# A change to a kernel

A Trainium2 kernel in Tile for eight cores. Each change is traced through the code before it is run; then its result is given, and at the end why.

## The inputs

From the reference program:

~~~python
D_MODEL = 2048
BATCH = 1
SEQ = 256
DEPTH = 1
DN_HEAD_DIM = 128
DN_HEADS = (D_MODEL // 2) // DN_HEAD_DIM
DN_WIDTH = DN_HEADS * DN_HEAD_DIM
CONV_WIDTH = 4
CHUNK = 64
POOL_WINDOWS = (2, 4, 8, 16)
POOL_GROUPS = len(POOL_WINDOWS)
POOL_WIDTH = D_MODEL - DN_WIDTH
POOL_GROUP_DIM = POOL_WIDTH // POOL_GROUPS
MIX_WIDTH = DN_WIDTH + POOL_WIDTH
IN_COLS = 4 * DN_WIDTH + 2 * DN_HEADS + POOL_WIDTH
N_EXPERTS = 16
N_GROUPS = 4
EXPERTS_PER_GROUP = N_EXPERTS // N_GROUPS
TOP_K = 2
D_EXPERT = 1024
DISPATCH_BLOCK = 128
PLE_DIM = 256
ALPHA = (2.0 * DEPTH) ** 0.25
BETA_INIT = (8.0 * DEPTH) ** -0.25
LN_EPS = 1e-5
RMS_EPS = 1e-6
kernel_name = "hybrid_deltanet_pool_groupmoe_deepnorm"
_drawn_inputs = setup_float32
def setup_float32(seed: int = 0) -> dict:
    key = jax.random.key(0)
    ks = jax.random.split(key, 24)
    f32 = jnp.float32
    nrm = lambda k, shape: jax.random.normal(k, shape, f32)
    dt = jnp.exp(jax.random.uniform(ks[5], (DEPTH, DN_HEADS), f32, math.log(1e-3), math.log(1e-1)))
    return {
        "x": nrm(ks[0], (BATCH, SEQ, D_MODEL)),
        "p": nrm(ks[1], (DEPTH, BATCH, SEQ, PLE_DIM)),
        "w_in": nrm(ks[2], (DEPTH, D_MODEL, IN_COLS)) * D_MODEL ** -0.5,
        "conv_w": nrm(ks[3], (DEPTH, CONV_WIDTH, 3 * DN_WIDTH)) * CONV_WIDTH ** -0.5,
        "a_log": jnp.log(jax.random.uniform(ks[4], (DEPTH, DN_HEADS), f32, 1.0, 16.0)),
        "dt_bias": dt + jnp.log(-jnp.expm1(-dt)),
        "dn_norm_w": 1.0 + 0.02 * nrm(ks[6], (DEPTH, DN_HEAD_DIM)),
        "pool_w": nrm(ks[7], (DEPTH, POOL_GROUPS, POOL_GROUP_DIM, POOL_GROUP_DIM)) * POOL_GROUP_DIM ** -0.5,
        "pool_scale": 1.0 + 0.1 * nrm(ks[8], (DEPTH, POOL_WIDTH)),
        "w_out": nrm(ks[9], (DEPTH, MIX_WIDTH, D_MODEL)) * (MIX_WIDTH ** -0.5 * BETA_INIT),
        "ln1_g": 1.0 + 0.02 * nrm(ks[10], (DEPTH, D_MODEL)),
        "ln1_b": 0.02 * nrm(ks[11], (DEPTH, D_MODEL)),
        "w_router": nrm(ks[12], (D_MODEL, N_EXPERTS)) * D_MODEL ** -0.5,
        "b_router": 0.01 * nrm(ks[13], (N_EXPERTS,)),
        "w_e_gate": nrm(ks[14], (DEPTH, N_EXPERTS, D_MODEL, D_EXPERT)) * D_MODEL ** -0.5,
        "w_e_up": nrm(ks[15], (DEPTH, N_EXPERTS, D_MODEL, D_EXPERT)) * D_MODEL ** -0.5,
        "w_e_down": nrm(ks[16], (DEPTH, N_EXPERTS, D_EXPERT, D_MODEL)) * (D_EXPERT ** -0.5 * BETA_INIT),
        "ln2_g": 1.0 + 0.02 * nrm(ks[17], (DEPTH, D_MODEL)),
        "ln2_b": 0.02 * nrm(ks[18], (DEPTH, D_MODEL)),
        "w_ple_proj": nrm(ks[19], (DEPTH, PLE_DIM, D_MODEL)) * (PLE_DIM ** -0.5 * BETA_INIT),
        "w_ple_gate": nrm(ks[20], (DEPTH, D_MODEL, D_MODEL)) * D_MODEL ** -0.5,
    }
def setup_float32(seed=0):
    import zlib
    import numpy as np
    out = dict(_drawn_inputs(seed))
    spreads = {}
    factors = {'dn_norm_w': 3.555, 'ln2_g': 2.948, 'ln2_b': 2.963}
    for name, (base, spread) in spreads.items():
        noise = np.random.default_rng([zlib.crc32(name.encode()), seed]).standard_normal(out[name].shape)
        drawn = base * np.exp(spread * noise) if base else spread * noise
        out[name] = __import__('jax').numpy.asarray(drawn.astype(out[name].dtype))
    for name, factor in factors.items():
        out[name] = (out[name] * factor).astype(out[name].dtype)
    return out
def setup_inputs():
    return {k: jnp.asarray(v).astype(jnp.bfloat16) for k, v in setup_float32(0).items()}
~~~

## The kernel

This version passes the check below. Parts that the changes do not touch are left out, as marked.

~~~python
import math
import ml_dtypes
import numpy as np
import concourse.bass as bass
import concourse.tile as tile
from concourse import mybir
from concourse.kernels.custom_comms.mesh import tile_mesh_allgather_device
BF = mybir.dt.bfloat16
F32 = mybir.dt.float32
F16 = mybir.dt.float16
I32 = mybir.dt.int32
ALU = mybir.AluOpType
ACT = mybir.ActivationFunctionType
AX = mybir.AxisListType
GROUP = [list(range(8))]
ALPHA = 2.0 ** 0.25
CORES = ("core_a", "core_b", "hbm")
WIN = 64
RING = 14
DEPTH = 4
DBG = None
def input_shard_spec():
# ... lines 23 to 55 left out
def kernel(tc, ins, outs):
# ... lines 57 to 61 left out
    SYNC = mybir.DependencyInfo(mybir.DependencyClass.Sync, mybir.DependencyReason.DATA)
    chain = []
    def wload(o, i):
        ins_ = nc.sync.dma_start(out=o, in_=i)
        if len(chain) >= DEPTH:
            tc.add_manual_dep(ins_.ins, chain[-DEPTH].ins.name, SYNC, reason="limit queued loads")
        chain.append(ins_)
        return ins_
    def dbg(name, ap):
        if DBG is not None:
            DBG(nc, name, ap)
    V, S, G, T = nc.vector, nc.scalar, nc.gpsimd, nc.tensor
    def allgather(o, i, pat):
        tile_mesh_allgather_device(tc, o, i, pat, replica_groups=GROUP)
    cpool_cm = tc.sbuf_pool(name="const", bufs=1)
    wpool_cm = tc.sbuf_pool(name="gu", bufs=1)
    ppool_cm = tc.psum_pool(name="psum", bufs=1)
    with cpool_cm as cp, wpool_cm as wp, ppool_cm as pp:
        def psum(name, shape=(128, 512), dt=F32):
            return pp.tile(list(shape), dt, name=name, tag="ps", bufs=4)
        def ctile(shape, dt, name, tag=None):
            return cp.tile(list(shape), dt, name=name, tag=tag or name)
        apool_cm = tc.sbuf_pool(name="pa", bufs=1)
        with apool_cm as ap_:
            def at(shape, dt, name, tag=None, bufs=1):
                return ap_.tile(list(shape), dt, name=name, tag=tag or name, bufs=bufs)
# ... lines 88 to 104 left out
            def load_head(t):
                for q in range(2):
                    wload(wq4[t][:, 8 * q:8 * q + 8], w_in[:, 8 * q:8 * q + 8, bass.ds(pid * 128 + t * 1024, 128)])
# ... lines 108 to 131 left out
            ones_f = ctile([128, 128], F32, "ones_f")
# ... lines 133 to 146 left out
            for i in range(4):
                t_ = pp.tile([128, 2, 256], F32, name=f"gu_ps{i}")
# ... lines 149 to 171 left out
            lnsl = ctile([128, 4, 256], BF, "lnsl")
# ... lines 173 to 179 left out
            def load_gu(e):
                t_ = wp.tile([128, 2, 16, 128], BF, name=f"guw{e}", tag="guw", bufs=RING)
                for k, nm in enumerate(("w_e_gate", "w_e_up")):
                    for q in range(2):
                        wload(t_[:, k, 8 * q:8 * q + 8].rearrange("p (j t) c -> p j t c", t=2),
                              ins[nm][0, e].rearrange("(j p t) c -> p j t c", j=8, t=2)[:, 4 * q:4 * q + 4])
                guw.append(t_)
            for e in range(RING):
                load_gu(e)
            def warm(n, bank=2):
                for i in range(n):
                    T.matmul(gu_ps[(bank + i) % 4 if n == 8 else bank][:].rearrange("p a b -> p (a b)"), lhsT=wz[:, 0:128], rhs=wz[:], start=True, stop=True)
# ... lines 192 to 211 left out
            PJ = [gu_ps[3][:, 0], gu_ps[0][:, 0], gu_ps[1][:, 0], gu_ps[0][:, 1]]
            PU = [gu_ps[2][:, 0], gu_ps[3][:, 1]]
            def projmm(t, c):
                mm(PJ[t], wq4[t][:, c, :], xT[:, c // 2, c % 2, :], c == 0, c == 15)
            def sigmoid(i, nm, shape=(128, 256)):
                s_ = at(list(shape), F32, nm)
                S.activation(out=s_[:], in_=i, func=ACT.Exp, scale=-1.0)
                S.activation(out=s_[:], in_=s_[:], func=ACT.Ln, bias=1.0)
                S.activation(out=s_[:], in_=s_[:], func=ACT.Exp, scale=-1.0)
                return s_
            CV = {}
            def conv(t):
                y = at([128, 256], F32, f"cv{t}")
                S.mul(out=y[:], in_=PJ[t], mul=cwT[:, 4 * t + 3:4 * t + 4])
                for d in (1, 2, 3):
                    V.scalar_tensor_tensor(out=y[:, d:256], in0=PJ[t][:, 0:256 - d], scalar=cwT[:, 4 * t + 3 - d:4 * t + 4 - d], in1=y[:, d:256], op0=ALU.mult, op1=ALU.add)
                CV[t] = (y, sigmoid(y[:], f"sg{t}"))
            def l2a(t):
                conv(t)
                y, sg = CV[t]
                V.tensor_mul(out=y[:], in0=y[:], in1=sg[:])
                sq = at([128, 256], BF, f"sq{t}")
                V.tensor_mul(out=sq[:], in0=y[:], in1=y[:])
                CV[t] = (y, sg, sq)
            def l2b(t, o):
                y, sg, sq = CV[t]
                pss = psum("pss", (128, 256))
                mm(pss[:], ones_b[:], sq[:], True, True)
                S.activation(out=sg[:], in_=pss[:], func=ACT.Ln, bias=eps6[:, 0:1])
                if t == 0:
                    S.activation(out=sg[:], in_=sg[:], func=ACT.Exp, scale=-0.5, bias=eps6[:, 1:2])
                else:
                    S.activation(out=sg[:], in_=sg[:], func=ACT.Exp, scale=-0.5)
                V.tensor_mul(out=o, in0=y[:], in1=sg[:])
# ... lines 246 to 252 left out
            zs = at([128, 256], F32, "zs")
            u = at([128, 2, 256], F16, "u")
            dT = at([128, 2, 256], F16, "dT")
            y1 = at([128, 2, 256], F16, "y1")
            evp = at([128, 8, 256], F16, "evp", tag="wq2")
            F = []
            def fill(n):
                for _ in range(min(n, len(F))):
                    F.pop(0)()
            def f_v():
                conv(2)
                V.tensor_mul(out=vT[:], in0=CV[2][0][:], in1=CV[2][1][:])
            def f_q():
                l2b(0, qT)
                V.tensor_mul(out=qd1[:], in0=qT[:, 128:256], in1=egB[:])
            def f_aq():
                paq = psum("paq", (128, 2, 128))
                for h in range(2):
                    mm(paq[:, h], kT[:, h * 128:(h + 1) * 128], qT[:, h * 128:(h + 1) * 128], True, True)
                V.tensor_mul(out=aq[:], in0=paq[:], in1=dec[:])
            def umm(h, c):
                mm(PU[h], xT[:, c // 2, c % 2, h * 128:(h + 1) * 128], wu[:, c, :], c == 0, c == 15)
                if c == 15:
                    S.copy(out=u[:, h], in_=PU[h])
            def f_tk():
                ptk = psum("ptk", (128, 4, 128), F16)
                for h in range(2):
                    T.transpose(ptk[:, h], kT[:, h * 128:(h + 1) * 128], id16[:])
                    T.transpose(ptk[:, 2 + h], vT[:, h * 128:(h + 1) * 128], id16[:])
                V.tensor_scalar(out=kdec0[:], in0=ptk[:, 0], scalar1=dec[:, 0, 127:128], scalar2=None, op0=ALU.mult)
                V.tensor_copy(out=vt[:], in_=ptk[:, 2:4])
            def f_z():
                sgz = sigmoid(PJ[3], "sgz")
                V.scalar_tensor_tensor(out=zs[:], in0=PJ[3], scalar=nwf[:, 0:1], in1=sgz[:], op0=ALU.mult, op1=ALU.mult)
            def f_pd():
                pd = psum("pd", (128, 2, 256))
                for k in range(2):
                    mm(pd[:, k, :], u[:, 0, k * 128:(k + 1) * 128], mtab[:, 0, :], True, False)
                    mm(pd[:, k, 128:256], u[:, 1, k * 128:(k + 1) * 128], mtab[:, 1, 128:256], False, True)
                S.copy(out=dT[:], in_=pd[:])
            def f_yp():
                pyp = psum("pyp", (128, 256))
                for k in range(2):
                    mm(pyp[:], pw[:, k], dT[:, k], k == 0, k == 1)
                V.tensor_scalar(out=y1[:, 1], in0=pyp[:], scalar1=nwf[:, 1:2], scalar2=None, op0=ALU.mult)
                allgather(evp[:], y1[:, 1], "R p f -> S p R f")
            def later(f, *args):
                F.append(lambda: f(*args))
            for c in range(16):
                later(projmm, 2, c)
            later(f_v)
            later(f_q)
            for c in range(16):
                later(umm, 0, c)
            later(f_aq)
            for c in range(16):
                later(umm, 1, c)
            later(f_tk)
            for c in range(8):
                later(projmm, 3, c)
            later(f_pd)
            for c in range(8, 16):
                later(projmm, 3, c)
            later(f_z)
            later(f_yp)
            pba = psum("pba", (128, 2, 16))
            for h in range(2):
                for c in range(16):
                    T.matmul(pba[:, h, :], lhsT=xT[:, c // 2, c % 2, h * 128:(h + 1) * 128], rhs=wba[:, c, :], start=(c == 0), stop=(c == 15))
            for c in range(16):
                projmm(1, c)
            ba_all = at([128, 2, 2, 8], F32, "ba_all")
            V.tensor_copy(out=ba_all[:].rearrange("p h a e -> p h (a e)"), in_=pba[:])
            ba = at([128, 2, 2], F32, "ba")
            V.tensor_copy(out=ba[:].unsqueeze(3), in_=ba_all[:, :, :, bass.ds(pid, 1)])
            beta = sigmoid(ba[:, :, 0], "beta", (128, 2))
            ya = at([128, 6, 2], F32, "ya")
            V.tensor_scalar(out=ya[:, 0], in0=ba[:, :, 1], scalar1=dtf[:, 1:2], scalar2=None, op0=ALU.add)
# ... lines 331 to 335 left out
            S.activation(out=ea[:], in_=dtf[:, 0:1], func=ACT.Exp)
            gg = at([128, 2], F32, "gg")
            V.tensor_scalar(out=gg[:], in0=ya[:, 3], scalar1=ea[:, 0:1], scalar2=-1.0, op0=ALU.mult, op1=ALU.mult)
            gbc = at([128, 2, 128], F32, "gbc")
            for h in range(2):
                V.tensor_scalar(out=gbc[:, h], in0=ones_f[:], scalar1=gg[:, h:h + 1], scalar2=None, op0=ALU.mult)
            pgam = psum("pgam", (128, 2))
            T.matmul(pgam[:], lhsT=uinclf[:], rhs=gg[:], start=True, stop=True)
            pgb = psum("pgb", (128, 2, 128))
            for h in range(2):
                T.matmul(pgb[:, h], lhsT=gbc[:, h], rhs=uinclf[:], start=True, stop=True)
            gam = at([128, 2], F32, "gam")
            V.tensor_copy(out=gam[:], in_=pgam[:])
            dec = at([128, 2, 128], F32, "dec")
            for h in range(2):
                V.scalar_tensor_tensor(out=dec[:, h], in0=pgb[:, h], scalar=gam[:, h:h + 1], in1=mneg[:], op0=ALU.subtract, op1=ALU.add)
            S.activation(out=dec[:], in_=dec[:], func=ACT.Exp)
            egB = at([128, 128], F32, "egB")
            S.activation(out=egB[:], in_=pgb[:, 1], func=ACT.Exp)
            neg1 = at([128, 1], F32, "neg1")
            S.activation(out=neg1[:], in_=gam[:, 1:2], func=ACT.Exp)
            V.tensor_scalar(out=neg1[:], in0=neg1[:], scalar1=-1.0, scalar2=None, op0=ALU.mult)
            l2a(1)
            for c in range(16):
                projmm(0, c)
            l2b(1, kT)
            l2a(0)
            pkk = psum("pkk", (128, 2, 128))
            for h in range(2):
                ks = kT[:, h * 128:(h + 1) * 128]
                T.matmul(pkk[:, h], lhsT=ks, rhs=ks, start=True, stop=True)
            fill(10)
            BT = at([128, 2, 128], BF, "BT")
            for h in range(2):
                V.scalar_tensor_tensor(out=BT[:, h], in0=pkk[:, h], scalar=beta[:, h:h + 1], in1=dec[:, h], op0=ALU.mult, op1=ALU.mult)
            def evac(h, o, i):
                if h == 0:
                    V.tensor_copy(out=o, in_=i)
                else:
                    S.copy(out=o, in_=i)
            NT, N1, LT = [], [], []
            for h in range(2):
                nt = at([128, 128], BF, f"NT{h}")
                V.tensor_mul(out=nt[:], in0=BT[:, h], in1=bd8)
                pn = psum("pn", (128, 128), BF)
                T.transpose(pn[:], nt[:], ident)
                n1 = at([128, 128], BF, f"N1{h}")
                evac(h, n1[:], pn[:])
# ... lines 384 to 387 left out
            X, XT = [None, None], [None, None]
            p2s = []
            fill(5)
            for h in range(2):
                p2 = psum("p2", (128, 2, 128))
# ... lines 393 to 396 left out
                p2s.append(n2)
            fill(4)
            for h in range(2):
                n2, n2T = p2s[h][:, 0], p2s[h][:, 1]
                p4 = psum("p4", (128, 4, 128))
                mm(p4[:, 0], n2T, n2, True, True)
                mm(p4[:, 1], n2, n2T, True, True)
                mm(p4[:, 2], ident, ident, True, False)
                mm(p4[:, 2], ident, N1[h][:], False, False)
                mm(p4[:, 2], ident, n2, False, False)
                mm(p4[:, 2], NT[h][:], n2, False, True)
                mm(p4[:, 3], ident, ident, True, False)
                mm(p4[:, 3], ident, NT[h][:], False, False)
                mm(p4[:, 3], ident, n2T, False, False)
                mm(p4[:, 3], n2, NT[h][:], False, True)
                n4 = at([128, 4, 128], BF, f"N4{h}")
                evac(h, n4[:], p4[:])
                p2s[h] = n4
            fill(3)
            for h in range(2):
                n4, n4T, P, PT = (p2s[h][:, k] for k in range(4))
                p8 = psum("p8", (128, 2, 128))
                mm(p8[:, 0], ident, P, True, False)
                mm(p8[:, 0], PT, n4, False, True)
                mm(p8[:, 1], ident, PT, True, False)
                mm(p8[:, 1], n4, PT, False, True)
                xx = at([128, 2, 128], BF, f"X{h}", bufs=2)
                evac(h, xx[:], p8[:])
                X[h] = xx
            for l in range(4):
                fill(5)
                ys = []
                for h in range(2):
                    py = psum("py", (128, 128))
                    mm(py[:], LT[h][:, l], X[h][:, 0], True, True)
                    y = at([128, 128], BF, f"Y{h}", bufs=2)
                    evac(h, y[:], py[:])
                    ys.append(y)
                fill(5)
                for h in range(2):
                    px = psum("px", (128, 2, 128))
                    if l < 3:
                        mm(px[:, 0], ident, X[h][:, 0], True, False)
                        mm(px[:, 0], X[h][:, 1], ys[h][:], False, True)
                    mm(px[:, 1], ident, X[h][:, 1], True, False)
                    mm(px[:, 1], ys[h][:], X[h][:, 1], False, True)
                    xx = at([128, 2, 128], BF, f"X{h}", bufs=2) if l < 3 else at([128, 2, 128], F16, f"XF{h}")
                    if l < 3:
                        evac(h, xx[:], px[:])
                    else:
                        evac(h, xx[:, 1], px[:, 1])
                    X[h] = xx
            fill(100)
            pu = psum("pu", (128, 128))
            mm(pu[:], X[0][:, 1], vt[:, 0], True, True)
            vn0 = at([128, 128], F16, "vn0")
            V.tensor_scalar(out=vn0[:], in0=pu[:], scalar1=beta[:, 0:1], scalar2=None, op0=ALU.mult)
            pS = psum("pS", (128, 128))
            mm(pS[:], kdec0[:], vn0[:], True, True)
            S1 = at([128, 128], F16, "S1")
            V.tensor_copy(out=S1[:], in_=pS[:])
            pks = psum("pks", (128, 128))
            mm(pks[:], kT[:, 128:256], S1[:], True, True)
            po = psum("po", (128, 256))
            mm(po[:, 0:128], vn0[:], aq[:, 0], True, True)
            R1 = at([128, 128], F16, "R1")
            V.scalar_tensor_tensor(out=R1[:], in0=pks[:], scalar=neg1[:, 0:1], in1=vt[:, 1], op0=ALU.mult, op1=ALU.add)
            pu1 = psum("pu1", (128, 128))
            mm(pu1[:], X[1][:, 1], R1[:], True, True)
            vn1 = at([128, 128], F16, "vn1")
            V.tensor_scalar(out=vn1[:], in0=pu1[:], scalar1=beta[:, 1:2], scalar2=None, op0=ALU.mult)
            mm(po[:, 128:256], S1[:], qd1[:], True, False)
            mm(po[:, 128:256], vn1[:], aq[:, 1], False, True)
            osq = at([128, 256], BF, "osq")
            S.activation(out=osq[:], in_=po[:], func=ACT.Square)
            pos_ = psum("pos_", (128, 256))
            mm(pos_[:], ones_b[:], osq[:], True, True)
            ro = at([128, 256], F32, "ro")
            S.activation(out=ro[:], in_=pos_[:], func=ACT.Ln, scale=1.0 / 128, bias=eps6[:, 0:1])
            S.activation(out=ro[:], in_=ro[:], func=ACT.Exp, scale=-0.5)
            V.tensor_mul(out=ro[:], in0=ro[:], in1=zs[:])
            V.tensor_mul(out=y1[:, 0], in0=po[:], in1=ro[:])
            dbg("y1", y1[:])
            evd = at([128, 8, 256], F16, "evd", tag="wq3")
            allgather(evd[:], y1[:, 0], "R p f -> S p R f")
            prt = at([128, 16, 16], F32, "prt")
            g1f = at([128, 2, 16], F32, "g1f")
            V.tensor_copy(out=g1f[:], in_=ln1p[:])
            s16 = at([128, 2, 16], F32, "s16")
            for k in range(2):
                V.tensor_mul(out=prt[:], in0=wr[:], in1=g1f[:, k].unsqueeze(2).to_broadcast([128, 16, 16]))
                V.tensor_reduce(out=s16[:, k], in_=prt[:].rearrange("p j e -> p e j"), axis=AX.X, op=ALU.add)
            pgw = psum("pgw", (128, 2, 16))
            mm(pgw[:], ones_f[:], s16[:], True, True)
            gwm = at([128, 16], F32, "gwm")
            V.tensor_scalar(out=gwm[:], in0=pgw[:, 0], scalar1=1.0 / 2048, scalar2=None, op0=ALU.mult)
            c16 = ctile([128, 16], F32, "c16")
            V.tensor_tensor(out=c16[:], in0=pgw[:, 1], in1=brb[:], op=ALU.add)
            g1sf = at([128, 2], F32, "g1sf")
            V.tensor_copy(out=g1sf[:], in_=g1s[:])
            wc = at([128, 2, 17], F32, "wc")
            V.memset(wc[:], 1.0)
            for k in range(2):
                V.scalar_tensor_tensor(out=wc[:, k, 0:16], in0=wrs[:, k], scalar=g1sf[:, k:k + 1], in1=gwm[:], op0=ALU.mult, op1=ALU.subtract)
            r32 = ctile([128, 2, 256], F32, "r32")
            e2i = ctile([128, 2, 18], F32, "e2i")
            sT = at([128, 2, 256], BF, "sT")
            e2r = ctile([128, 2, 256], BF, "e2r")
            rT = at([128, 2, 256], F32, "rT")
            pmT, pm = gu_ps[1], gu_ps[2]
            def mixT(w, ev, k):
                for R in range(8):
                    T.matmul(pmT[:, k], lhsT=wos[w][:, R, k * 128:(k + 1) * 128], rhs=ev[:, R, :], start=w == 1 and R == 0 and k == 0, stop=w == 0 and R == 7, skip_group_check=True)
            def mix(w, ev, h):
                for R in range(8):
                    T.matmul(pm[:, h], lhsT=ev[:, R, h * 128:(h + 1) * 128], rhs=wos[w][:, R, :], start=w == 1 and R == 0 and h == 0, stop=w == 0 and R == 7, skip_group_check=True)
            for k in range(2):
                mixT(1, evp, k)
            for h in range(2):
                mix(1, evp, h)
            warm(4, 3)
            for k in range(2):
                mixT(0, evd, k)
            for k in range(2):
                V.scalar_tensor_tensor(out=rT[:, k].rearrange("p (a n) -> p a n", a=1), in0=xT[:, bass.ds(pid, 1), k, :], scalar=ALPHA, in1=pmT[:, k].rearrange("p (a n) -> p a n", a=1), op0=ALU.mult, op1=ALU.add)
                S.activation(out=sT[:, k], in_=rT[:, k], func=ACT.Square)
            mix(0, evd, 0)
# ... lines 524 to 527 left out
            for h in range(2):
                for k in range(2):
                    mm(pl[:, h, 0:17], rT[:, k, h * 128:(h + 1) * 128], wc[:, k], k == 0, k == 1)
            mix(0, evd, 1)
            e2done = V.tensor_copy(out=e2i[:], in_=pl[:])
            with tc.issue_after(e2done.ins):
                for h in range(2):
                    V.scalar_tensor_tensor(out=r32[:, h], in0=xs_[:, h], scalar=ALPHA, in1=pm[:, h], op0=ALU.mult, op1=ALU.add)
                V.tensor_copy(out=e2r[:], in_=r32[:])
            dbg("r32", r32[:])
            plg = psum("plg", (128, 2, 2, 8), BF)
            for k in range(2):
                for t in range(2):
                    T.transpose(plg[:, k, t, :], lnrows[:, k, t::2], ident[0:8, 0:8])
            gb1 = ctile([128, 2, 2, 8], F32, "gb1")
            V.tensor_copy(out=gb1[:], in_=plg[:])
            pl2 = psum("pl2", (128, 2, 2, 8), BF)
            for m in range(2):
                for k in range(2):
                    T.transpose(pl2[:, m, k, :], lnrows[:, 2 + m, k * 128:(k + 1) * 128], ident[0:8, 0:8])
            gb2 = ctile([128, 2, 8, 2], BF, "gb2")
            V.tensor_copy(out=gb2[:].rearrange("p k r m -> p m k r"), in_=pl2[:])
            g2f = ctile([128, 2], F32, "g2f")
            V.tensor_copy(out=g2f[:], in_=g2s[:])
            ppT = psum("ppT", (128, 2, 2, 128), BF)
            for h in range(2):
                for k in range(2):
                    T.transpose(ppT[:, k, h], pb_[:, h, k * 128:(k + 1) * 128], ident)
            pT = at([128, 2, 256], BF, "pT")
            S.copy(out=pT[:], in_=ppT[:].rearrange("p k h n -> p k (h n)"))
            hp = ctile([128, 2, 256], F32, "hp")
            for h in range(2):
                ppp = psum("ppp", (128, 256))
                for k in range(2):
                    mm(ppp[:], pT[:, k, h * 128:(h + 1) * 128], wpp[:, k], k == 0, k == 1)
                S.mul(out=hp[:, h], in_=ppp[:], mul=0.5)
            hpb = ctile([128, 2, 256], F32, "hpb")
            for h in range(2):
                V.tensor_tensor(out=hpb[:, h], in0=hp[:, h], in1=lnsl[:, 3], op=ALU.add)
            io = ctile([128, 512], F16, "io")
            G.iota(io[:], [[1, 512]], base=0, channel_multiplier=0, allow_small_or_imprecise_dtypes=True)
            tm = ctile([128, 2, 16], F32, "tm")
            ta = ctile([128, 2, 16], F32, "ta")
            ti = ctile([128, 32], F32, "ti")
            G.iota(ti[:], [[0, 2], [1, 16]], base=0, channel_multiplier=0, allow_small_or_imprecise_dtypes=True)
            tiv = ti[:].rearrange("p (h e) -> p h e", h=2)
            V.tensor_scalar(out=tm[:], in0=tiv, scalar1=-(2.0 ** -21), scalar2=1.0, op0=ALU.mult, op1=ALU.add)
            V.tensor_scalar(out=ta[:], in0=tiv, scalar1=-1e-30, scalar2=16e-30, op0=ALU.mult, op1=ALU.add)
            pat = ctile([128, 32], F32, "pat")
            V.tensor_scalar(out=pat[:], in0=ti[:], scalar1=0.5, scalar2=None, op0=ALU.is_gt)
            warm(7, 3)
        bpool_cm = tc.sbuf_pool(name="pb", bufs=1, reuse_waits="tile")
        dpool_cm = tc.sbuf_pool(name="pdn", bufs=1, reuse_waits="tile")
        with dpool_cm as dp:
          hall = dp.tile([128, 9, 512], BF, name="hall")
          G.memset(hall[:, 8, :], 0.0)
          hidT = dp.tile([128, 768], BF, name="hidT")
          CwT = dp.tile([128, 4, 256], BF, name="CwT")
          ax1 = dp.tile([128, 2, 256], F32, name="ax1")
          axT = dp.tile([128, 2, 256], F32, name="axT")
          with bpool_cm as bp:
            def bt(shape, dt, name):
                return bp.tile(list(shape), dt, name=name)
            evf = ctile([128, 8, 2, 18], F32, "evf")
            allgather(evf[:].rearrange("p r h f -> p r (h f)"), e2i[:].rearrange("p h f -> p (h f)"), "R p f -> S p R f")
            evb = ctile([128, 8, 2, 256], BF, "evb", "x8")
            allgather(evb[:].rearrange("p r h f -> p r (h f)"), e2r[:].rearrange("p h f -> p (h f)"), "R p f -> S p R f")
            sm = bt([128, 2, 18], F32, "sm")
            V.tensor_reduce(out=sm[:], in_=evf[:].rearrange("p r h f -> p h f r"), axis=AX.X, op=ALU.add)
            mu = bt([128, 2], F32, "mu")
            var = bt([128, 2], F32, "var")
# ... lines 599 to 601 left out
            V.tensor_mul(out=var[:], in0=mu[:], in1=mu[:])
            V.scalar_tensor_tensor(out=var[:], in0=sm[:, :, 17], scalar=1.0 / 2048, in1=var[:], op0=ALU.mult, op1=ALU.subtract)
            V.tensor_scalar(out=var[:], in0=var[:], scalar1=0.0, scalar2=None, op0=ALU.max)
            S.activation(out=var[:], in_=var[:], func=ACT.Ln, bias=eps6[:, 2:3])
# ... lines 606 to 608 left out
            for h in range(2):
                V.scalar_tensor_tensor(out=lg[:, h], in0=sm[:, h, 0:16], scalar=rstd[:, h:h + 1], in1=c16[:], op0=ALU.mult, op1=ALU.add)
            dbg("lg", lg[:])
            mx = bt([128, 2], F32, "mx")
            V.tensor_reduce(out=mx[:], in_=lg[:], axis=AX.X, op=ALU.max)
            V.tensor_tensor(out=lg[:], in0=lg[:], in1=mx[:].unsqueeze(2).to_broadcast([128, 2, 16]), op=ALU.subtract)
            ex = bt([128, 2, 16], F32, "ex")
            S.activation(out=ex[:], in_=lg[:], func=ACT.Exp)
# ... lines 617 to 621 left out
            kf = key[:].rearrange("p h g e -> p h (g e)")
            V.tensor_mul(out=kf, in0=ex[:], in1=tm[:])
            V.tensor_tensor(out=kf, in0=kf, in1=ta[:], op=ALU.add)
            m1 = bt([128, 2, 4], F32, "m1")
            m2 = bt([128, 2, 4], F32, "m2")
            k1 = bt([128, 2, 4, 4], F32, "k1")
            k2 = bt([128, 2, 4, 4], F32, "k2")
            key2 = bt([128, 2, 4, 4], F32, "key2")
            b44 = lambda a: a.unsqueeze(3).to_broadcast([128, 2, 4, 4])
            V.tensor_reduce(out=m1[:], in_=key[:], axis=AX.X, op=ALU.max)
            V.tensor_tensor(out=k1[:], in0=key[:], in1=b44(m1[:]), op=ALU.is_equal)
            V.scalar_tensor_tensor(out=key2[:], in0=k1[:], scalar=-4.0, in1=key[:], op0=ALU.mult, op1=ALU.add)
# ... lines 634 to 670 left out
            P = bt([128, 2, 512], BF, "P")
# ... lines 672 to 694 left out
            gsem = tc.alloc_semaphore("gsem")
            xes = {}
            def window(e):
                xe = bp.tile([128, 2, 16, WIN], BF, name="xe", bufs=2)
                for q in range(2):
                    xes["last"] = V.tensor_copy(out=xe[:, q], in_=xg[:, bass.ds(st_v[e + q], 8192)].rearrange("p (c n) -> p c n", n=512)[:, :, 0:WIN])
                xes[e] = xe
            window(0)
            firstx = xes["last"]
            for e in range(0, 16, 2):
# ... lines 705 to 713 left out
                        def over(c, first, lastc):
                            for q in range(2):
                                for k in range(2):
                                    if c is None:
                                        l_, r_ = wz[:, 0:128], wz[:, 0:256 - WIN]
                                    else:
                                        l_ = guw[e + q][:, k].rearrange("p c n -> p (c n)")[:, bass.ds(c * 128, 128)]
                                        r_ = xg[:, bass.ds(st_pe[e + q] + c * 512 + WIN, 256 - WIN)]
                                    mm(gus[q][:, k, WIN:256], l_, r_, first, lastc)
# ... lines 723 to 761 left out
                for q in range(2):
                    h1 = bp.tile([128, 256], F32, name="h1", bufs=2)
# ... lines 764 to 766 left out
          with epool_cm as ep:
            def et(shape, dt, name):
                return ep.tile(list(shape), dt, name=name)
            wds = []
            for e in range(0, 16, 2):
                t_ = wp.tile([128, 2, 8, 256], BF, name=f"wd{e}", tag="guw", bufs=RING)
# ... lines 773 to 777 left out
            YT = et([128, 2, 768], BF, "YT")
            dsem = tc.alloc_semaphore("dsem")
            wg = wp.tile([128, 8, 2, 256], BF, name="wg", tag="guw", bufs=RING)
# ... lines 781 to 786 left out
            for e in range(0, 16, 2):
                he = ep.tile([128, 2, 8, WIN], BF, name=f"he{e}")
# ... lines 789 to 797 left out
                        def over2(c, first, lastc):
                            for q in range(2):
                                for k in range(2):
                                    if c is None:
                                        l_, r_ = wz[:, 0:128], wz[:, 0:256 - WIN]
                                    else:
                                        l_ = wdt[:, q].rearrange("p r c -> p (r c)")[:, bass.ds(c * 256 + k * 128, 128)]
                                        r_ = hf[:, bass.ds(st_pe[e + q] + c * 512 + WIN, 256 - WIN)]
                                    mm(yps[q][:, k, WIN:256], l_, r_, first, lastc)
# ... lines 807 to 819 left out
            for q in range(4):
                for k in range(2):
                    T.transpose(py_[:, q, k], YT[:, k, q * 128:(q + 1) * 128], ident)
            Y = et([128, 4, 256], BF, "Y")
            V.tensor_copy(out=Y[:, 0:2], in_=py_[:, 0:2].rearrange("p q k c -> p q (k c)"))
            S.copy(out=Y[:, 2:4], in_=py_[:, 2:4].rearrange("p q k c -> p q (k c)"))
            r2 = et([128, 2, 256], F32, "r2")
            jk2 = et([128, 256], F32, "jk2")
            ev4 = []
            for h in range(2):
                hs = slice(h * 128, (h + 1) * 128)
# ... lines 831 to 841 left out
                for k in range(2):
                    V.scalar_tensor_tensor(out=e4b[:, k * 128:(k + 1) * 128], in0=prt2[:, k], scalar=g2f[:, k:k + 1], in1=axT[:, k, hs], op0=ALU.mult, op1=ALU.add)
                ev = et([128, 8, 130], F32, f"ev4{h}")
                allgather(ev[:], e4i[:], "R p f -> S p R f")
                ev4.append(ev)
            dbg("r2", r2[:])
            mh = et([128, 2], F32, "mh")
# ... lines 849 to 854 left out
            for R in range(8):
                for k in range(2):
                    mm(pgw2[:], gb2[:, k, R, :], wg[:, R, k, :], R == 0 and k == 0, R == 7 and k == 1)
            gw = et([2, 256], F32, "gw")
            S.copy(out=gw[:], in_=pgw2[:])
            for h in range(2):
                sm2 = et([128, 2], F32, f"sm2{h}")
                V.tensor_reduce(out=sm2[:], in_=ev4[h][:, :, 128:130].rearrange("p r f -> p f r"), axis=AX.X, op=ALU.add)
                ms = et([128, 2], F32, f"ms{h}")
                va2 = et([128, 1], F32, f"va2{h}")
                rs2 = et([128, 2], F32, f"rs2{h}")
                V.tensor_scalar(out=ms[:, 0:1], in0=sm2[:, 0:1], scalar1=-1.0 / 2048, scalar2=None, op0=ALU.mult)
                V.tensor_mul(out=va2[:], in0=ms[:, 0:1], in1=ms[:, 0:1])
                V.scalar_tensor_tensor(out=va2[:], in0=sm2[:, 1:2], scalar=1.0 / 2048, in1=va2[:], op0=ALU.mult, op1=ALU.subtract)
                V.tensor_scalar(out=va2[:], in0=va2[:], scalar1=0.0, scalar2=1e-5, op0=ALU.max, op1=ALU.add)
                G.tensor_tensor(out=rs2[:, 0:1], in0=va2[:], in1=mh[:, 0:1], op=ALU.pow)
                V.tensor_mul(out=ms[:, 1:2], in0=va2[:], in1=rs2[:, 0:1])
                V.tensor_scalar(out=rs2[:, 1:2], in0=rs2[:, 0:1], scalar1=0.5, scalar2=None, op0=ALU.mult)
                pms = psum("pms", (2, 128))
                T.transpose(pms[:], ms[:], identf[:])
                msT = et([2, 128], F32, f"msT{h}")
                V.tensor_copy(out=msT[:], in_=pms[:])
                pg = psum("pg", (128, 256))
                for R in range(8):
                    for k in range(2):
                        mm(pg[:], ev4[h][:, R, k * 64:(k + 1) * 64].bitcast(BF), wg[:, R, k, :], R == 0 and k == 0, False)
                mm(pg[:], msT[:], gw[:], False, True)
                if h == 0:
                    warm(4)
                S.activation(out=lo[:, h], in_=pg[:], func=ACT.Tanh, scale=rs2[:, 1:2])
                V.tensor_scalar(out=x2[:, h], in0=r2[:, h], scalar1=ms[:, 0:1], scalar2=rs2[:, 0:1], op0=ALU.add, op1=ALU.mult)
                V.tensor_tensor(out=x2[:, h], in0=x2[:, h], in1=lnsl[:, 2], op=ALU.mult)
                V.tensor_tensor(out=x2[:, h], in0=x2[:, h], in1=hpb[:, h], op=ALU.add)
                V.tensor_mul(out=lo[:, h], in0=lo[:, h], in1=hp[:, h])
                e5i = et([128, 256], BF, f"e5i{h}")
                V.tensor_tensor(out=e5i[:], in0=lo[:, h], in1=x2[:, h], op=ALU.add)
# ... lines 891 to 895 left out
~~~

## The check

Each version is built for the chip and then run in the instruction-level simulator with its race detector on. The run must end, and the outputs must be finite and agree with the reference within bounds. A version can fail by a data race, a semaphore race, a deadlock, NaN or inf, wrong values, a read of memory that it has not written, or a refusal by the build. The simulator fills memory that was never written with NaN and refuses most reads of bytes that still belong to an earlier tile. Tile gives a tile its slot at its first write; tiles of one tag take their slots in the order in which the code first writes them, while other ready work may be reordered; a deadlock over slots is found when the kernel is built.

## Change 1, to the kernel above

~~~diff
--- before.py
+++ after.py
@@ -308,19 +308,20 @@
             for c in range(16):
                 later(umm, 1, c)
             later(f_tk)
-            for c in range(8):
+            later(f_pd)
+            for c in range(4):
                 later(projmm, 3, c)
-            later(f_pd)
-            for c in range(8, 16):
+            later(f_yp)
+            for c in range(4, 16):
                 later(projmm, 3, c)
             later(f_z)
-            later(f_yp)
             pba = psum("pba", (128, 2, 16))
             for h in range(2):
                 for c in range(16):
                     T.matmul(pba[:, h, :], lhsT=xT[:, c // 2, c % 2, h * 128:(h + 1) * 128], rhs=wba[:, c, :], start=(c == 0), stop=(c == 15))
             for c in range(16):
                 projmm(1, c)
+            l2a(1)
             ba_all = at([128, 2, 2, 8], F32, "ba_all")
             V.tensor_copy(out=ba_all[:].rearrange("p h a e -> p h (a e)"), in_=pba[:])
             ba = at([128, 2, 2], F32, "ba")
@@ -339,6 +340,8 @@
             gbc = at([128, 2, 128], F32, "gbc")
             for h in range(2):
                 V.tensor_scalar(out=gbc[:, h], in0=ones_f[:], scalar1=gg[:, h:h + 1], scalar2=None, op0=ALU.mult)
+            for c in range(16):
+                projmm(0, c)
             pgam = psum("pgam", (128, 2))
             T.matmul(pgam[:], lhsT=uinclf[:], rhs=gg[:], start=True, stop=True)
             pgb = psum("pgb", (128, 2, 128))
@@ -355,16 +358,13 @@
             neg1 = at([128, 1], F32, "neg1")
             S.activation(out=neg1[:], in_=gam[:, 1:2], func=ACT.Exp)
             V.tensor_scalar(out=neg1[:], in0=neg1[:], scalar1=-1.0, scalar2=None, op0=ALU.mult)
-            l2a(1)
-            for c in range(16):
-                projmm(0, c)
             l2b(1, kT)
             l2a(0)
             pkk = psum("pkk", (128, 2, 128))
             for h in range(2):
                 ks = kT[:, h * 128:(h + 1) * 128]
                 T.matmul(pkk[:, h], lhsT=ks, rhs=ks, start=True, stop=True)
-            fill(10)
+            fill(6)
             BT = at([128, 2, 128], BF, "BT")
             for h in range(2):
                 V.scalar_tensor_tensor(out=BT[:, h], in0=pkk[:, h], scalar=beta[:, h:h + 1], in1=dec[:, h], op0=ALU.mult, op1=ALU.mult)
@@ -424,7 +424,7 @@
                 evac(h, xx[:], p8[:])
                 X[h] = xx
             for l in range(4):
-                fill(5)
+                fill(4)
                 ys = []
                 for h in range(2):
                     py = psum("py", (128, 128))
@@ -432,7 +432,7 @@
                     y = at([128, 128], BF, f"Y{h}", bufs=2)
                     evac(h, y[:], py[:])
                     ys.append(y)
-                fill(5)
+                fill(4)
                 for h in range(2):
                     px = psum("px", (128, 2, 128))
                     if l < 3:
@@ -446,23 +446,26 @@
                     else:
                         evac(h, xx[:, 1], px[:, 1])
                     X[h] = xx
-            fill(100)
             pu = psum("pu", (128, 128))
             mm(pu[:], X[0][:, 1], vt[:, 0], True, True)
+            fill(4)
             vn0 = at([128, 128], F16, "vn0")
             V.tensor_scalar(out=vn0[:], in0=pu[:], scalar1=beta[:, 0:1], scalar2=None, op0=ALU.mult)
             pS = psum("pS", (128, 128))
             mm(pS[:], kdec0[:], vn0[:], True, True)
+            fill(4)
             S1 = at([128, 128], F16, "S1")
             V.tensor_copy(out=S1[:], in_=pS[:])
             pks = psum("pks", (128, 128))
             mm(pks[:], kT[:, 128:256], S1[:], True, True)
             po = psum("po", (128, 256))
             mm(po[:, 0:128], vn0[:], aq[:, 0], True, True)
+            fill(4)
             R1 = at([128, 128], F16, "R1")
             V.scalar_tensor_tensor(out=R1[:], in0=pks[:], scalar=neg1[:, 0:1], in1=vt[:, 1], op0=ALU.mult, op1=ALU.add)
             pu1 = psum("pu1", (128, 128))
             mm(pu1[:], X[1][:, 1], R1[:], True, True)
+            fill(100)
             vn1 = at([128, 128], F16, "vn1")
             V.tensor_scalar(out=vn1[:], in0=pu1[:], scalar1=beta[:, 1:2], scalar2=None, op0=ALU.mult)
             mm(po[:, 128:256], S1[:], qd1[:], True, False)
@@ -475,29 +478,10 @@
             S.activation(out=ro[:], in_=pos_[:], func=ACT.Ln, scale=1.0 / 128, bias=eps6[:, 0:1])
             S.activation(out=ro[:], in_=ro[:], func=ACT.Exp, scale=-0.5)
             V.tensor_mul(out=ro[:], in0=ro[:], in1=zs[:])
-            V.tensor_mul(out=y1[:, 0], in0=po[:], in1=ro[:])
+            y1done = V.tensor_mul(out=y1[:, 0], in0=po[:], in1=ro[:])
             dbg("y1", y1[:])
             evd = at([128, 8, 256], F16, "evd", tag="wq3")
             allgather(evd[:], y1[:, 0], "R p f -> S p R f")
-            prt = at([128, 16, 16], F32, "prt")
-            g1f = at([128, 2, 16], F32, "g1f")
-            V.tensor_copy(out=g1f[:], in_=ln1p[:])
-            s16 = at([128, 2, 16], F32, "s16")
-            for k in range(2):
-                V.tensor_mul(out=prt[:], in0=wr[:], in1=g1f[:, k].unsqueeze(2).to_broadcast([128, 16, 16]))
-                V.tensor_reduce(out=s16[:, k], in_=prt[:].rearrange("p j e -> p e j"), axis=AX.X, op=ALU.add)
-            pgw = psum("pgw", (128, 2, 16))
-            mm(pgw[:], ones_f[:], s16[:], True, True)
-            gwm = at([128, 16], F32, "gwm")
-            V.tensor_scalar(out=gwm[:], in0=pgw[:, 0], scalar1=1.0 / 2048, scalar2=None, op0=ALU.mult)
-            c16 = ctile([128, 16], F32, "c16")
-            V.tensor_tensor(out=c16[:], in0=pgw[:, 1], in1=brb[:], op=ALU.add)
-            g1sf = at([128, 2], F32, "g1sf")
-            V.tensor_copy(out=g1sf[:], in_=g1s[:])
-            wc = at([128, 2, 17], F32, "wc")
-            V.memset(wc[:], 1.0)
-            for k in range(2):
-                V.scalar_tensor_tensor(out=wc[:, k, 0:16], in0=wrs[:, k], scalar=g1sf[:, k:k + 1], in1=gwm[:], op0=ALU.mult, op1=ALU.subtract)
             r32 = ctile([128, 2, 256], F32, "r32")
             e2i = ctile([128, 2, 18], F32, "e2i")
             sT = at([128, 2, 256], BF, "sT")
@@ -514,6 +498,26 @@
                 mixT(1, evp, k)
             for h in range(2):
                 mix(1, evp, h)
+            with tc.issue_after(y1done.ins):
+                prt = at([128, 16, 16], F32, "prt")
+                g1f = at([128, 2, 16], F32, "g1f")
+                V.tensor_copy(out=g1f[:], in_=ln1p[:])
+                s16 = at([128, 2, 16], F32, "s16")
+                for k in range(2):
+                    V.tensor_mul(out=prt[:], in0=wr[:], in1=g1f[:, k].unsqueeze(2).to_broadcast([128, 16, 16]))
+                    V.tensor_reduce(out=s16[:, k], in_=prt[:].rearrange("p j e -> p e j"), axis=AX.X, op=ALU.add)
+                pgw = psum("pgw", (128, 2, 16))
+                mm(pgw[:], ones_f[:], s16[:], True, True)
+                gwm = at([128, 16], F32, "gwm")
+                V.tensor_scalar(out=gwm[:], in0=pgw[:, 0], scalar1=1.0 / 2048, scalar2=None, op0=ALU.mult)
+                c16 = ctile([128, 16], F32, "c16")
+                V.tensor_tensor(out=c16[:], in0=pgw[:, 1], in1=brb[:], op=ALU.add)
+                g1sf = at([128, 2], F32, "g1sf")
+                V.tensor_copy(out=g1sf[:], in_=g1s[:])
+                wc = at([128, 2, 17], F32, "wc")
+                V.memset(wc[:], 1.0)
+                for k in range(2):
+                    V.scalar_tensor_tensor(out=wc[:, k, 0:16], in0=wrs[:, k], scalar=g1sf[:, k:k + 1], in1=gwm[:], op0=ALU.mult, op1=ALU.subtract)
             warm(4, 3)
             for k in range(2):
                 mixT(0, evd, k)
@@ -535,46 +539,47 @@
                     V.scalar_tensor_tensor(out=r32[:, h], in0=xs_[:, h], scalar=ALPHA, in1=pm[:, h], op0=ALU.mult, op1=ALU.add)
                 V.tensor_copy(out=e2r[:], in_=r32[:])
             dbg("r32", r32[:])
-            plg = psum("plg", (128, 2, 2, 8), BF)
-            for k in range(2):
-                for t in range(2):
-                    T.transpose(plg[:, k, t, :], lnrows[:, k, t::2], ident[0:8, 0:8])
-            gb1 = ctile([128, 2, 2, 8], F32, "gb1")
-            V.tensor_copy(out=gb1[:], in_=plg[:])
-            pl2 = psum("pl2", (128, 2, 2, 8), BF)
-            for m in range(2):
-                for k in range(2):
-                    T.transpose(pl2[:, m, k, :], lnrows[:, 2 + m, k * 128:(k + 1) * 128], ident[0:8, 0:8])
-            gb2 = ctile([128, 2, 8, 2], BF, "gb2")
-            V.tensor_copy(out=gb2[:].rearrange("p k r m -> p m k r"), in_=pl2[:])
-            g2f = ctile([128, 2], F32, "g2f")
-            V.tensor_copy(out=g2f[:], in_=g2s[:])
-            ppT = psum("ppT", (128, 2, 2, 128), BF)
-            for h in range(2):
-                for k in range(2):
-                    T.transpose(ppT[:, k, h], pb_[:, h, k * 128:(k + 1) * 128], ident)
-            pT = at([128, 2, 256], BF, "pT")
-            S.copy(out=pT[:], in_=ppT[:].rearrange("p k h n -> p k (h n)"))
-            hp = ctile([128, 2, 256], F32, "hp")
-            for h in range(2):
-                ppp = psum("ppp", (128, 256))
-                for k in range(2):
-                    mm(ppp[:], pT[:, k, h * 128:(h + 1) * 128], wpp[:, k], k == 0, k == 1)
-                S.mul(out=hp[:, h], in_=ppp[:], mul=0.5)
-            hpb = ctile([128, 2, 256], F32, "hpb")
-            for h in range(2):
-                V.tensor_tensor(out=hpb[:, h], in0=hp[:, h], in1=lnsl[:, 3], op=ALU.add)
-            io = ctile([128, 512], F16, "io")
-            G.iota(io[:], [[1, 512]], base=0, channel_multiplier=0, allow_small_or_imprecise_dtypes=True)
-            tm = ctile([128, 2, 16], F32, "tm")
-            ta = ctile([128, 2, 16], F32, "ta")
-            ti = ctile([128, 32], F32, "ti")
-            G.iota(ti[:], [[0, 2], [1, 16]], base=0, channel_multiplier=0, allow_small_or_imprecise_dtypes=True)
-            tiv = ti[:].rearrange("p (h e) -> p h e", h=2)
-            V.tensor_scalar(out=tm[:], in0=tiv, scalar1=-(2.0 ** -21), scalar2=1.0, op0=ALU.mult, op1=ALU.add)
-            V.tensor_scalar(out=ta[:], in0=tiv, scalar1=-1e-30, scalar2=16e-30, op0=ALU.mult, op1=ALU.add)
-            pat = ctile([128, 32], F32, "pat")
-            V.tensor_scalar(out=pat[:], in0=ti[:], scalar1=0.5, scalar2=None, op0=ALU.is_gt)
+            with tc.issue_after(e2done.ins):
+                plg = psum("plg", (128, 2, 2, 8), BF)
+                for k in range(2):
+                    for t in range(2):
+                        T.transpose(plg[:, k, t, :], lnrows[:, k, t::2], ident[0:8, 0:8])
+                gb1 = ctile([128, 2, 2, 8], F32, "gb1")
+                V.tensor_copy(out=gb1[:], in_=plg[:])
+                pl2 = psum("pl2", (128, 2, 2, 8), BF)
+                for m in range(2):
+                    for k in range(2):
+                        T.transpose(pl2[:, m, k, :], lnrows[:, 2 + m, k * 128:(k + 1) * 128], ident[0:8, 0:8])
+                gb2 = ctile([128, 2, 8, 2], BF, "gb2")
+                V.tensor_copy(out=gb2[:].rearrange("p k r m -> p m k r"), in_=pl2[:])
+                g2f = ctile([128, 2], F32, "g2f")
+                V.tensor_copy(out=g2f[:], in_=g2s[:])
+                ppT = psum("ppT", (128, 2, 2, 128), BF)
+                for h in range(2):
+                    for k in range(2):
+                        T.transpose(ppT[:, k, h], pb_[:, h, k * 128:(k + 1) * 128], ident)
+                pT = at([128, 2, 256], BF, "pT")
+                S.copy(out=pT[:], in_=ppT[:].rearrange("p k h n -> p k (h n)"))
+                hp = ctile([128, 2, 256], F32, "hp")
+                for h in range(2):
+                    ppp = psum("ppp", (128, 256))
+                    for k in range(2):
+                        mm(ppp[:], pT[:, k, h * 128:(h + 1) * 128], wpp[:, k], k == 0, k == 1)
+                    S.mul(out=hp[:, h], in_=ppp[:], mul=0.5)
+                hpb = ctile([128, 2, 256], F32, "hpb")
+                for h in range(2):
+                    V.tensor_tensor(out=hpb[:, h], in0=hp[:, h], in1=lnsl[:, 3], op=ALU.add)
+                io = ctile([128, 512], F16, "io")
+                G.iota(io[:], [[1, 512]], base=0, channel_multiplier=0, allow_small_or_imprecise_dtypes=True)
+                tm = ctile([128, 2, 16], F32, "tm")
+                ta = ctile([128, 2, 16], F32, "ta")
+                ti = ctile([128, 32], F32, "ti")
+                G.iota(ti[:], [[0, 2], [1, 16]], base=0, channel_multiplier=0, allow_small_or_imprecise_dtypes=True)
+                tiv = ti[:].rearrange("p (h e) -> p h e", h=2)
+                V.tensor_scalar(out=tm[:], in0=tiv, scalar1=-(2.0 ** -21), scalar2=1.0, op0=ALU.mult, op1=ALU.add)
+                V.tensor_scalar(out=ta[:], in0=tiv, scalar1=-1e-30, scalar2=16e-30, op0=ALU.mult, op1=ALU.add)
+                pat = ctile([128, 32], F32, "pat")
+                V.tensor_scalar(out=pat[:], in0=ti[:], scalar1=0.5, scalar2=None, op0=ALU.is_gt)
             warm(7, 3)
         bpool_cm = tc.sbuf_pool(name="pb", bufs=1, reuse_waits="tile")
         dpool_cm = tc.sbuf_pool(name="pdn", bufs=1, reuse_waits="tile")
@@ -870,17 +875,15 @@
                 G.tensor_tensor(out=rs2[:, 0:1], in0=va2[:], in1=mh[:, 0:1], op=ALU.pow)
                 V.tensor_mul(out=ms[:, 1:2], in0=va2[:], in1=rs2[:, 0:1])
                 V.tensor_scalar(out=rs2[:, 1:2], in0=rs2[:, 0:1], scalar1=0.5, scalar2=None, op0=ALU.mult)
+                pg = psum("pg", (128, 256))
+                for R in range(8):
+                    for k in range(2):
+                        mm(pg[:], ev4[h][:, R, k * 64:(k + 1) * 64].bitcast(BF), wg[:, R, k, :], R == 0 and k == 0, False)
                 pms = psum("pms", (2, 128))
                 T.transpose(pms[:], ms[:], identf[:])
                 msT = et([2, 128], F32, f"msT{h}")
                 V.tensor_copy(out=msT[:], in_=pms[:])
-                pg = psum("pg", (128, 256))
-                for R in range(8):
-                    for k in range(2):
-                        mm(pg[:], ev4[h][:, R, k * 64:(k + 1) * 64].bitcast(BF), wg[:, R, k, :], R == 0 and k == 0, False)
                 mm(pg[:], msT[:], gw[:], False, True)
-                if h == 0:
-                    warm(4)
                 S.activation(out=lo[:, h], in_=pg[:], func=ACT.Tanh, scale=rs2[:, 1:2])
                 V.tensor_scalar(out=x2[:, h], in0=r2[:, h], scalar1=ms[:, 0:1], scalar2=rs2[:, 0:1], op0=ALU.add, op1=ALU.mult)
                 V.tensor_tensor(out=x2[:, h], in0=x2[:, h], in1=lnsl[:, 2], op=ALU.mult)
~~~

### Trace

1. Hunks in order.
 - Filler queue: `f_pd` goes directly behind `f_tk`, `f_yp` goes behind four `projmm(3, c)`, twelve `projmm(3, c)` follow, then `f_z`. Touches `gu_ps[0][:, 1]`, `u`, `dT`, `y1[:, 1]`, `evp`.
 - `l2a(1)` moves up behind `projmm(1, c)`; `projmm(0, c)` moves ahead of `pgam`. Touches `gu_ps[0][:, 0]` and `gu_ps[3][:, 0]`.
 - `fill(10)` becomes `fill(6)`; both `fill(5)` of the `l` loop become `fill(4)`.
 - `fill(100)` before `pu` is removed; `fill(4)` after `mm(pu…)`, after `mm(pS…)` and after `mm(po[:, 0:128]…)`; `fill(100)` after `mm(pu1…)`.
 - The router-weight block (`prt` to `wc`) moves behind `mix(1, evp, h)` under `tc.issue_after(y1done.ins)`.
 - The constants block goes under `tc.issue_after(e2done.ins)`.
 - Final loop: `pg` is opened before `pms`; `warm(4)` is removed.

2. Does the new queue keep producers ahead of consumers within itself? Index the list: `projmm(2)` 0–15, `f_v` 16, `f_q` 17, `umm(0)` 18–33, `f_aq` 34, `umm(1)` 35–50, `f_tk` 51, `f_pd` 52, `projmm(3, 0..3)` 53–56, `f_yp` 57, `projmm(3, 4..15)` 58–69, `f_z` 70. That is 71 entries. `f_pd` reads `u[:, 0]` and `u[:, 1]`, copied at entries 33 and 50; `f_yp` reads `dT` from entry 52; `f_z` reads `PJ[3]` finished at 69. Inside the queue the order holds.

3. `evp` has the tag `wq2`, the name suggesting that it takes the place of the third projection weight. `f_yp` at 57 comes after all of `projmm(2)` at 0–15, and those matmuls are the printed readers of that weight. `evd` with tag `wq3` is first written after `fill(100)`, so after entry 69. The slot order is sound.

4. PSUM sharing after the move of `projmm`. `PJ[1]` and `PJ[3]` share bank `gu_ps[0]`; `PJ[0]` and `PU[1]` share `gu_ps[3]`. The Trainium skill (PSUM — Partial Sum Buffer) states that a first matmul clears written bits over the whole bank and quadrants, not the data. `projmm(1)` ends its 16 steps before entry 53 opens `PJ[3]`, and `projmm(0)` ends before entry 35 opens `PU[1]`. No two groups are open together in either bank. `l2a(1)` reads a complete `PJ[1]`, and `projmm(0)` writes another bank. Nothing is lost there.

5. The fill counts need a run by hand, since work outside the queue consumes its results. In the old text: 10 + 5 + 4 + 3 = 22, then four trips of 5 + 5 give 62, then `fill(100)` empties the queue before `pu`. So `f_tk` was always popped before `mm(pu[:], X[0][:, 1], vt[:, 0], True, True)`.

 New text: `fill(6)` pops 0–5, `fill(5)` pops 6–10, `fill(4)` pops 11–14, `fill(3)` pops 15–17. Cumulative 18. Trip l=0 pops 18–21 and 22–25; l=1 pops 26–33; l=2 pops 34–41; l=3 pops 42–45 and 46–49. After the loop 50 entries have run, the last being `umm(1, 14)`.

6. Which entry is `f_tk`? It is 51, so it and `umm(1, 15)` at 50 are still in the list when the loop ends. The next lines are `pu = psum("pu", (128, 128))` and `mm(pu[:], X[0][:, 1], vt[:, 0], True, True)`. Only then comes `fill(4)`, which pops 50, 51, 52 and 53.

 Is there another writer of `vt`? The printed writer is `V.tensor_copy(out=vt[:], in_=ptk[:, 2:4])` inside `f_tk`. `vt` is not bound in the printed lines; its allocation lies among the omitted ones. `f_v` writes `vT`, a different name, which `f_tk` transposes. So in the order in which the code issues instructions, the `pu` matmul reads `vt[:, 0]` before its first write.

7. Could dependency tracking repair this by putting the copy first? Dependencies follow the traced order: a read traced before a write is a write-after-read edge, so the copy has to follow the matmul. The data cannot arrive in time on any schedule. A tile also receives its slot at its first write, so at that matmul `vt` has no written bytes of its own. This is a read of memory that was never written.

 Hidden lines 384–387 and 393–396 could change the count only with further `fill` calls; none is printed, and what surrounds them is the making of `LT` and `n2`.

8. The other tail consumers. `kdec0` is read by `mm(pS…)` after the first `fill(4)`, so after entry 51. `aq` was written at 34, `qd1` at 17. The second `fill(4)` pops 54–57 and includes `f_yp`; the third pops 58–61; the last pops 62–70. `zs` is ready before `V.tensor_mul(out=ro[:], in0=ro[:], in1=zs[:])`. Only `vt` is early; its later read in `R1` is in order.

9. Four `ps` slots in the tail. With `pu` unread, `ptk` and `pd` are taken and released by their own copies, leaving room. `pyp` comes beside `pS`; `f_z` takes no `ps` tile. No slot cycle arises from these.

10. Moved router block. `issue_after(y1done.ins)` adds edges on the Vector engine only. Nothing that feeds `y1done` reads `prt`, `s16`, `gwm` or `wc`; `wc` is read later by the `pl` matmuls, and `c16` by `lg`. The edges point forward.

11. Constants block under `e2done`: the Vector work there feeds `hpb`, `gb1`, `gb2`, `tm`, `ta`, none read before `e2done` in the printed lines. `pT` and `hp` come from the Scalar engine, outside the edge. Nothing circular.

12. Final loop: `pg` stays open while `pms` is transposed into another `ps` tile, hence another bank, so the written bits of `pg` survive until `mm(pg[:], msT[:], gw[:], False, True)`. The removed `warm(4)` wrote only the `gu_ps` tile it warms. Sound.

13. Weighing: one fault, certain on every schedule, is the `pu` matmul reading `vt` two queue entries before `f_tk` fills it. NaN would be the downstream sign if the access were let through, and a builder stalled on a slotless tile is a lesser possibility. The expected first failure is the read of unwritten memory.

Verdict before the run: it reads memory that it has not written, or goes out of bounds (chance of passing: 4 in 100).

### Result

The version read memory that it had not written, or went out of bounds.

~~~text
concourse.bass_interp.WorkerFailure: Worker process crashed during simulation: 1 (exit code 1), 2 (exit code 1), 3 (exit code 1), 4 (exit code 1), 5 (exit code 1), 6 (exit code 1), 7 (exit code 1), 8 (exit code 1)
Worker 1 raised RuntimeError: Attempt to read data for sbuf tensor vt_354 (id: 65) accessed memory that's uninitialized
(The other workers' errors are in this exception's `raised`, and on stderr.)
~~~

## Trying a fix

Step 6 found this fault: `vt_354` in worker 1's message is the `vt` read by the `pu` matmul while entries 50 and 51 are still queued. A repair can pop `umm(1, 15)` and `f_tk` first, and leave the remaining filler in the tail.

~~~diff
--- before.py
+++ after.py
@@ -447,4 +447,5 @@
                         evac(h, xx[:, 1], px[:, 1])
                     X[h] = xx
+            fill(2)
             pu = psum("pu", (128, 128))
             mm(pu[:], X[0][:, 1], vt[:, 0], True, True)
~~~

`fill(2)` pops entries 50 and 51, so `vt` and `kdec0` are written before `pu` and `pS`. The later fills pop 52–55, 56–59, 60–63 and 64–70, which keeps `f_pd` before `f_yp` and `f_z` before `ro`. `ptk` now precedes `pu` among four `ps` slots, and its copies free it. The remaining risk is an omitted line, or a second fault from the moved blocks that the early crash hid; both look unlikely. Chance of passing: 88 in 100.

The patched version passed the check.

The run confirms the cause and showed no second fault; the patched version was not run on a chip. It cures the fault: the `vt` copy is now issued before its reader. It gives up only `umm(1, 15)` and `f_tk` as filler behind the `pu` matmul. Raising `fill(6)` to `fill(8)` would also pop entry 51 in time; that was not tried. The moved blocks were not tested one by one.

## Why change 1 failed

The rule that decides the case comes from the code and the settled behaviour of Tile: `later` issues nothing until `fill` pops the entry, and a read issued before a write of the same tile is not moved behind it. Before the change, 62 entries were popped by the end of the `l` loop, `f_tk` among them, and `fill(100)` popped the rest ahead of `pu`.

A chip would likely be harmed too (not run): the first-chunk product would use leftover bytes.

The trace in hindsight. Steps 5 to 7 decided it, and they hold. The message settles step 13's doubt: the build went through and the read was refused, with no stall over slots and no NaN reported first. Step 6 leaned on the omitted allocation of `vt`, and the count on omitted lines 384–387 and 393–396 holding no further `fill`; both runs agree with that. The trace named no second fault, and the moved router, constants and `pg` blocks that it passed stand also in the patched version, which passed.

To carry over. Where a change alters the counts that drain a queue of deferred work, reorders the queue, or moves a drain or a reader past the other, count the entries popped before each reader and check that the entry writing its operand is among them.
